# A change to a kernel

A Trainium2 kernel in raw Bass. Each change is traced through the code before it is run; then its result is given, and at the end why.

## The inputs

From the reference program:

~~~python
D_MODEL = 1024
BATCH = 1
SEQ = 512
DEPTH = 1
GRID_W = 64
N_Q_HEADS = 16
N_KV_HEADS = 4
HEAD_DIM = 64
ROPE_THETA = 10000.0
Q_BLOCK = 128
SSD_EXPAND = 2
D_INNER = SSD_EXPAND * D_MODEL
SSD_HEAD_DIM = 64
N_SSD_HEADS = D_INNER // SSD_HEAD_DIM
N_SSD_GROUPS = 4
D_STATE = 128
D_CONV = 5
CHUNK = 128
D_FF = 4 * D_MODEL
EPS = 1e-6
ATTN_Q_DIM = N_Q_HEADS * HEAD_DIM
ATTN_KV_DIM = N_KV_HEADS * HEAD_DIM
CONV_DIM = D_INNER + 2 * N_SSD_GROUPS * D_STATE
D_IN_PROJ = ATTN_Q_DIM + 2 * ATTN_KV_DIM + CONV_DIM + D_INNER + 2 * N_SSD_HEADS + 2 * D_MODEL
DEPTH_2 = 2
N_A = max(1, DEPTH_2 // 2)
N_B = DEPTH_2 - N_A
D_RNN = 1280
RNN_BLOCKS = 10
RNN_BW = D_RNN // RNN_BLOCKS
CONV_WIDTH = 4
LRU_C = 8.0
N_HEADS = 8
QK_NOPE = 128
QK_ROPE = 64
V_DIM = 128
KV_RANK = 256
Q_RANK = 384
ATTN_SCALE = (QK_NOPE + QK_ROPE) ** -0.5
_drawn_inputs = setup_inputs
def setup_inputs(seed=0):
    out = dict(first_inputs(seed))
    for name, value in second_inputs(seed + 1).items():
        if name != "x":
            out[name + "_2"] = value
    return out
def setup_inputs(seed=0):
    import zlib
    import numpy as np
    out = dict(_drawn_inputs(seed))
    spreads = {}
    factors = {'norm1_w': 8.0,
     'norm2_w': 5.822,
     'q_norm_w': 8.0,
     'k_norm_w': 8.0,
     'conv_b': 8.0,
     'ssd_D': 8.0,
     'ssd_norm_w': 8.0,
     'norm_a_2': 4.027,
     'b_rg_2': 8.0,
     'b_ig_2': 8.0,
     'norm_kv_2': 8.0,
     'kv_norm_2': 8.0,
     'norm_b_2': 8.0,
     'q_norm_2': 8.0,
     'final_norm_2': 2.839}
    for name, (base, spread) in spreads.items():
        noise = np.random.default_rng([zlib.crc32(name.encode()), seed]).standard_normal(out[name].shape)
        drawn = base * np.exp(spread * noise) if base else spread * noise
        out[name] = __import__('jax').numpy.asarray(drawn.astype(out[name].dtype))
    for name, factor in factors.items():
        out[name] = (out[name] * factor).astype(out[name].dtype)
    return out
~~~

## The kernel

This version passes the check below. Parts that the changes do not touch are left out, as marked.

~~~python
from contextlib import ExitStack
import concourse.bass as bass
from concourse import mybir
F32 = mybir.dt.float32
F32R = mybir.dt.float32r
BF16 = mybir.dt.bfloat16
ALU = mybir.AluOpType
ACT = mybir.ActivationFunctionType
AX = mybir.AxisListType.X
P = 128
D_MODEL, SEQ = 1024, 512
N_Q, N_KV, HD = 16, 4, 64
D_INNER, N_GROUPS, D_STATE, N_SSD = 2048, 4, 128, 32
D_FF = 4096
D_RNN, RNN_BLOCKS = 1280, 10
N_HEADS, QK_NOPE, QK_ROPE, V_DIM, KV_RANK, Q_RANK = 8, 128, 64, 128, 256, 384
# ... lines 17 to 19 left out
KT = D_MODEL // P
NCH = SEQ // P
PAIRS = D_INNER // P
PPG = PAIRS // N_GROUPS
# ... lines 24 to 26 left out
RT = D_RNN // P
# ... lines 28 to 31 left out
AHEAD = 2
_PRM = [("norm1", KT), ("norm2", KT), ("qn", 1), ("kn", 1), ("cw", 5 * 24), ("cb", 24), ("ssdD", PAIRS),
        ("ssdn", PAIRS), ("na", KT), ("cw2", 4 * RT), ("cb2", RT), ("brg", RT), ("big", RT), ("lam", RT),
        ("nkv", KT), ("kvn", CKT), ("nb", KT), ("qn2", CQT), ("fin", KT), ("bada", 6 * KT), ("c", KT)]
PCOL, _n = {}, 0
for _name, _w in _PRM:
    PCOL[_name] = (_n, _w)
# ... lines 39 to 44 stand in the diff
        nonlocal at
        tiles[name] = (len(tiles), at, blocks)
# ... lines 47 to 70 stand in the diff
        tile(("k", t), KT)
    for c in range(NCH):
# ... lines 73 to 101 left out
    for h in range(N_HEADS):
        tile(("qr", h), CQT)
        tile(("kn", h), CKT)
        tile(("qn", h), CQT)
        tile(("vh", h), CKT)
        tile(("gh", h), KT)
    for m in range(KT):
        tile(("ob", m), KT)
    if at % BPS:
        order.append(("pad", BPS - at % BPS))
# ... lines 112 to 117 stand in the diff
         + [("n2", KT), ("na", KT), ("nkv", KT), ("ckv", CKT), ("cq", CQT), ("fin", KT)])
NORM_AT, STAT_AT, _n = {}, {}, 0
for _j, (_name, _w) in enumerate(NORMS):
    NORM_AT[_name], STAT_AT[_name] = _j, (_n, _w)
# ... lines 122 to 125 left out
def slab_of(name):
    return TILES[name][1] // BPS
LAST_TILE = {}
for _name in TILES:
    _, _at, _b = TILES[_name]
    for _s in range(_at // BPS, (_at + _b - 1) // BPS + 1):
        LAST_TILE[_s] = TILES[_name][0]
class Steps:
    def __init__(self, eng, sem):
        self.eng, self.sem, self.n = eng, sem, 0
    def __call__(self, ins):
        ins.then_inc(self.sem, 1)
        self.n += 1
    def settle(self):
        self.eng.wait_ge(self.sem, self.n)
def build(nc, d):
    with ExitStack() as ctx:
# ... lines 143 to 145 left out
        def sem(name):
            return ctx.enter_context(nc.semaphore(name))
# ... lines 148 to 156 left out
        xF = sb("x_stream", [P, KT, SEQ])
        aH, aL = sb("a_hi", [P, KT, SEQ], F32R), sb("a_lo", [P, KT, SEQ], F32R)
        bH, bL = sb("b_hi", [P, KT, SEQ], F32R), sb("b_lo", [P, KT, SEQ], F32R)
# ... lines 160 to 162 left out
        tbc = sb("dt_bias_and_A_log", [P, 4 * N_SSD])
# ... lines 164 to 169 left out
        def col(name, i=0, n=1):
            a = PCOL[name][0] + i
            return prm[:, a:a + n]
        modc, gain1, gain2 = small[:, 0:48], small[:, 48:56], small[:, 56:64]
        csl, cth, eps = small[:, 64:72], small[:, 72:80], small[:, 80:81]
        w05, cwh, hbr = small[:, 82:98], small[:, 98:242], small[:, 242:262]
        nsp, lt = small[:, 262:272], small[:, 272:312]
# ... lines 177 to 180 left out
        with Arena():
            csB = sb("cs_rows", [P, 4, SEQ])
            Ex = sb("C_decayed", [P, 4, SEQ])
            Dm = sb("M", [P, 4, SEQ])
# ... lines 185 to 188 left out
            CB = [sb(n, [P, SEQ]) for n in ("CB_f", "CB_b")]
            prev = sb("states", [P, 2, 3, P])
            xsF = [sb(f"x_feat{b}", [P, SEQ]) for b in range(2)]
            R2 = 2 * N_SSD
            dtT, csT, aT, wS, decB, dtw = (sb(n, [P, NCH, R2]) for n in ("dt", "cs", "a", "dt_decay", "chunk_decay",
                                                                          "dt_work"))
            dtx = sb("dt_work2", [P, NCH, R2])
# ... lines 196 to 215 left out
        with Arena():
# ... lines 217 to 223 left out
                                  for n in ("knope_hi", "knope_lo", "qnope_hi", "qnope_lo"))
            vm = [sb(f"v_tok{b}", [P, NCH, V_DIM]) for b in range(2)]
# ... lines 226 to 232 stand in the diff
        zth = [t[4][:, :], t[5][:, :]]
        t_yz = [xsF[0][:, :], xsF[1][:, :]]
        s_in, s_x, s_rope, s_x2, s_out = sem("inputs_in"), sem("x_in"), sem("rope_in"), sem("x_again"), sem("out_done")
# ... lines 236 to 242 stand in the diff
        ada_acc, ada_red, mod_ready = sem("ada_added"), sem("ada_reduced"), sem("mod_ready")
        c_th = sem("silu_c")
        sq_ready, stat_mm, std_ready, rstd_ready = sem("square"), sem("square_summed"), sem("std"), sem("rstd")
        nfull = sem("normed")
        hiA, hiB, hiC, hiY, hiK, hiX = (sem(f"hi_{n}") for n in "ABCYKX")
        rdyA, rdyB, rdyC, rdyY, rdyK, rdyX = (sem(f"ready_{n}") for n in "ABCYKX")
        sp_x, sp_e = sem("softplus_arg"), sem("softplus_exp")
# ... lines 250 to 257 stand in the diff
        y_done, y_ev, yz_ready = sem("y_psum"), sem("y_out"), sem("y_gated")
        k_ready, q_ready, fills = sem("k_ready"), sem("q_ready"), sem("fills")
        rope_done = sem("roped")
        qk_done, exp_done, pv_done, o_ev = sem("scores"), sem("probs"), sem("pv"), sem("attn_out")
        mx_done, mx_red, rows_done, row_ready = sem("max_scores"), sem("max_taken"), sem("max_row"), sem("max_row_in_q")
        mrg = sem("merged")
        lam_e, lam_l = sem("lam_exp"), sem("lam_ln")
        c20, rg_th, ig_th, t2_done, xbi_done, s_done, xbs_done = (sem(n) for n in (
            "conv2_first", "rg_tanh", "ig_tanh", "tanh_half", "gated_x", "sqrt_done", "gated_x_scaled"))
        g_th, y2_ready = sem("gate_tanh"), sem("y2_ready")
        ck_x = sem("c_normed")
        kr_ready, kn_hi, qr_ready, qn_hi, gh_th = (sem(n) for n in (
            "krope", "kn_hi", "qrope", "qn_hi", "gate2_tanh"))
        qk2, exp2, pv2, o2, mxd2, mxr2, rows2, row2, yb = (sem(n) for n in (
            "scores2", "probs2", "pv2", "attn2_out", "max2_scores", "max2_taken", "max2_row", "max2_row_in_q", "attn2_gated"))
        fin_ready = sem("final_ready")
        rope2_in = sem("rope2_in")
# ... lines 275 to 286 stand in the diff
        @block.sync
        def _(sp):
            for n, dst in (("prm", prm), ("cst", cst), ("cstb", cstb), ("tb", tbc)):
                src = d[n].partition_broadcast(P) if n == "tb" else d[n]
                sp.dma_start(dst[:, :], src).then_inc(s_in, 16)
            for p in range(KT):
# ... lines 293 to 295 left out
                if p == 1:
                    sp.dma_start(xF[:, :, :], d["x"]).then_inc(s_x, 16)
# ... lines 298 to 301 left out
            for m in range(KT):
                sp.wait_ge(fin_ready, m + 1)
                sp.dma_start(d["out"][m], xF[:, m, :]).then_inc(s_out, 16)
            sp.wait_ge(s_out, 16 * KT)
        @block.gpsimd
        def _(pool):
            for s in range(N_SLABS):
                pool.wait_ge(hi_done, s + 1)
                nc.gpsimd.tensor_tensor(wlo[s % RING][:, :], raw[s % RING][:, :], r32(whi[s % RING][:, :]),
                                        ALU.subtract).then_inc(lo_done, 1)
        @block.scalar
        def _(act):
# ... lines 314 to 316 left out
            def hi_upto(s):
                while state["hi"] <= min(s, N_SLABS - 1):
                    n = state["hi"]
                    act.wait_ge(w_in[n % RING], 16 * (n // RING + 1))
                    if n >= RING:
                        act.wait_ge(gemm_done, LAST_TILE.get(n - RING, 0) + 1)
                    A(whi[n % RING][:, :], raw[n % RING][:, :], ACT.Copy).then_inc(hi_done, 1)
                    state["hi"] += 1
# ... lines 325 to 327 left out
            def square(norm, k, src, scale=1.0):
# ... lines 329 to 331 left out
                A(sq[n % 2][:, :], src, ACT.Square, scale=scale).then_inc(sq_ready, 1)
            def root(norm, scale):
# ... lines 334 to 337 left out
                A(std[:, :], PST[:, :], ACT.Sqrt, bias=eps, scale=scale).then_inc(std_ready, 1)
            act.wait_ge(s_in, 64)
            act.wait_ge(vec_prep, 1)
            A(cth, col("c", 0, KT), ACT.Tanh, scale=0.5).then_inc(c_th, 1)
            act.wait_ge(s_x, 16)
            for k in range(KT):
                square("n1", k, xF[:, k, :])
            root("n1", 1.0 / D_MODEL)
            hi_upto(AHEAD)
            for k in range(KT):
                act.wait_ge(nfull, k + 1)
# ... lines 349 to 375 stand in the diff
            act.wait_ge(cs_sb, 1)
            act.dma_start(d["cs"], csF[:, :]).then_inc(cs_dram, 16)
            act.wait_ge(tot_e, 1)
            A(wS[:, :, :], dtw[:, :, :], ACT.Exp).then_inc(wdec, 1)
            def load_cs(i):
                src = d["cs"].rearrange("(d h) n -> d h n", d=2)[:, 2 * i:2 * i + 2, :]
                act.dma_start(csB[:, :, :].rearrange("p (d h) n -> p d h n", d=2),
# ... lines 383 to 390 stand in the diff
                    act.wait_ge(bt_done, g + 1)
                    A(BT[:, :, :], PM[:, :], ACT.Copy).then_inc(bt_ev, 1)
                act.wait_ge(csb_in, 16 * (i + 1))
# ... lines 394 to 414 stand in the diff
            act.wait_ge(ce_ready, PAIRS)
            act.dma_start(rope1[:, :, :], d["rope1"]).then_inc(s_rope, 16)
            def qk_copy(name, w, j):
                tile_in(name)
                square(name, 0, gb(name)[:, :])
# ... lines 420 to 425 left out
            for c in range(NCH):
                tile_in(("v", c))
                if c == 0:
                    act.wait_ge(y_done, PAIRS)
# ... lines 430 to 433 left out
            def max_row(h):
                act.wait_ge(rows_done, h + 1)
                A(qH[h % 4][HD:HD + 1, :], M[0][0:1, :], ACT.Copy, scale=-1.0).then_inc(row_ready, 1)
            max_row(0)
            for h in range(N_Q):
                u = h // 2
                for c in range(NCH):
# ... lines 441 to 444 left out
                    A(PT[:, c, :], S[n % 2][:, :], ACT.Exp, scale=HD ** -0.5).then_inc(exp_done, 1)
# ... lines 446 to 451 left out
                if h % 2:
                    act.wait_ge(o_ev, h + 1)
                    if u == 0:
                        wait_tile(act, ("so", N_GROUPS - 1, KT - 1))
                    A(bH[:, u, :], t[4 + u % 2][:, :], ACT.Copy).then_inc(hiB, 1)
# ... lines 457 to 464 left out
            for m in range(KT):
# ... lines 466 to 473 left out
                A(cH[:, m, :], t[4 + m % 2][:, :], ACT.Copy, scale=0.5).then_inc(hiC, 1)
# ... lines 475 to 477 left out
            act.dma_start(xF[:, :, :], d["x"]).then_inc(s_x2, 16)
# ... lines 479 to 483 left out
            for k in range(KT):
                act.wait_ge(nfull, KT + k + 1)
                A(aH[:, k, :], t[k % 2][:, :], ACT.Identity, bias=modc[:, 3 * KT + k:3 * KT + k + 1]).then_inc(hiA, 1)
            for f in range(FQ):
                for m in range(KT):
                    n = KT * f + m
                    tile_in(("m1", f, m))
                    if n >= 2:
                        act.wait_ge(rdyB, 24 + n - 1)
                    inc_evac(A(t[2 + n % 2][:, :], gb(("m1", f, m))[:, :], ACT.Relu), ("m1", f, m))
                    wait_evac(act, ("m1", f, m))
                    A(bH[:, m, :], t[2 + n % 2][:, :], ACT.Square).then_inc(hiB, 1)
# ... lines 496 to 504 left out
            def gates(n):
# ... lines 506 to 514 left out
                inc_evac(A(t[4 + n % 2][:, :], gb(("ig", n))[:, :], ACT.Tanh, scale=0.5,
                           bias=hbr[:, RT + n:RT + n + 1]), ("ig", n))
# ... lines 517 to 519 left out
            for n in range(RT):
# ... lines 521 to 523 left out
                A(xacc[n % 2][:, :], gb(("xb", n))[:, :], ACT.Identity, scale=col("cw2", 3 * RT + n),
                  bias=col("cb2", n)).then_inc(c20, 1)
# ... lines 526 to 533 left out
            act.wait_ge(t2_done, RT)
            for n in range(RT):
                if n >= 2:
                    act.wait_ge(xbs_done, n - 1)
                A(t[2 + n % 2][:, :], t2[:, n, :], ACT.Sqrt, scale=-1.0).then_inc(s_done, 1)
            for n in range(RT):
                tile_in(("gt", n))
                A(t[4 + n % 2][:, :], gb(("gt", n))[:, :], ACT.Tanh, scale=0.5).then_inc(g_th, 1)
                act.wait_ge(y2_ready, n + 1)
                dst, ev = (bH[:, n, :], hiB) if n < KT else (yH[:, n - KT, :], hiY)
                A(dst, t[n % 2][:, :], ACT.Copy, scale=0.5).then_inc(ev, 1)
# ... lines 545 to 548 left out
            act.wait_ge(xbs_done, RT)
            act.wait_ge(rdyY, RT - KT)
# ... lines 551 to 555 left out
            for k in range(KT):
                act.wait_ge(nfull, 4 * KT + k + 1)
                A(bH[:, k, :], t[k % 2][:, :], ACT.Copy).then_inc(hiB, 1)
# ... lines 559 to 577 left out
            def head_gemms1(h):
                hi_upto(slab_of(("qn", h)) + AHEAD)
                tile_in(("kn", h))
                A(knH[h % 2][:, :], gb(("kn", h))[:, :], ACT.Copy).then_inc(kn_hi, 1)
                tile_in(("qn", h))
                A(qnH[h % 2][:, :], gb(("qn", h))[:, :], ACT.Copy).then_inc(qn_hi, 1)
            def head_gemms2(h):
                tile_in(("vh", h))
                inc_evac(A(vm[h % 2][:, :, :], gb(("vh", h))[:, :], ACT.Copy), ("vh", h))
                tile_in(("gh", h))
                A(t[4 + h % 2][:, :], gb(("gh", h))[:, :], ACT.Tanh, scale=0.5).then_inc(gh_th, 1)
            def max_row2(h):
                act.wait_ge(rows2, h + 1)
                A(qrH[h % 2][QK_ROPE:QK_ROPE + 1, :], M[0][0:1, :], ACT.Copy, scale=-1.0).then_inc(row2, 1)
# ... lines 592 to 594 left out
            for h in range(N_HEADS):
                for c in range(NCH):
# ... lines 597 to 600 left out
                    A(PT2[:, c, c * P:SEQ], S[n % 2][:, c * P:SEQ], ACT.Exp,
                      scale=(QK_NOPE + QK_ROPE) ** -0.5).then_inc(exp2, 1)
# ... lines 603 to 607 left out
                A(aH[:, h, :], t[2][:, :], ACT.Copy, scale=0.5).then_inc(hiA, 1)
            for m in range(KT):
                hi_upto(slab_of(("ob", m)) + AHEAD)
                wait_evac(act, ("ob", m))
                square("fin", m, xF[:, m, :])
            root("fin", 1.0 / D_MODEL)
        @block.tensor
# ... lines 615 to 623 stand in the diff
                    if n == at or n % BPS == 0:
                        pe.wait_ge(lo_done, n // BPS + 1)
# ... lines 626 to 630 left out
            def feature_tile(name, hi, lo, ready=None):
                start(name)
                blocks = TILES[name][2]
                for k, (b, o) in enumerate(weights(name)):
                    if ready:
                        pe.wait_ge(ready[0], ready[1] + k + 1)
                    ins = split_mm(gb(name)[:, :], whi[b][:, o:o + P], wlo[b][:, o:o + P], hi(k), lo(k), k == 0,
                                   k == blocks - 1)
                ins.then_inc(gemm_done, 1)
            def in_a(k):
                return aH[:, k, :]
            def in_a_lo(k):
# ... lines 643 to 655 left out
            def ada_reduce(src, j):
# ... lines 657 to 659 left out
                for b in range(ADA_W // P):
                    ins = mm(ADA[:, b:b + 1], src[:, b * P:(b + 1) * P], ones[:, 0:1], start=True, stop=True)
                ins.then_inc(ada_red, 1)
            pe.wait_ge(s_in, 64)
# ... lines 664 to 672 stand in the diff
                    b, o = blk[k // 2]
                    o += k % 2 * R2
                    ins = split_mm(gb(name)[:, c * R2:(c + 1) * R2], aH[:, k, c * P:(c + 1) * P],
# ... lines 676 to 683 stand in the diff
                    r = slice(dd * N_SSD, (dd + 1) * N_SSD)
                    mm(STB[:, c * R2 + dd * N_SSD:c * R2 + (dd + 1) * N_SSD], tri, aT[:, c, r], start=True, stop=True)
# ... lines 686 to 695 stand in the diff
                if i:
                    pe.wait_ge(xs_sc, i)
# ... lines 698 to 700 left out
                if pg == 0:
                    pe.wait_ge(conv_done, CONV_AT[("C", g)] + 1)
# ... lines 703 to 707 left out
                    ins.then_inc(bt_done, 1)
                    for c in range(NCH):
# ... lines 710 to 722 stand in the diff
                if i:
                    pe.wait_ge(rec_done, i)
                for c in range(NCH - 1):
# ... lines 726 to 733 stand in the diff
                if i:
                    pe.wait_ge(y_ev, i)
                for hh in range(2):
                    hp = slice(hh * HD, (hh + 1) * HD)
                    for c in range(NCH):
                        w = slice(c * P, (c + 1) * P)
                        out = YP[hp, w]
                        mm(out, XS[2][:, c, hp], Dm[:, hh, w], start=True, stop=False)
                        if c:
                            mm(out, prev[:, 0, c - 1, hp], Ex[:, hh, w], start=False, stop=False)
                        if c < NCH - 1:
# ... lines 745 to 759 stand in the diff
            W2 = KVT * P
            blk = list(weights(("v", 0)))
            for c in range(NCH):
                start(("v", c))
                for k in range(KT):
                    b, o = blk[KVT * k]
                    ins = split_mm(gb(("v", c))[:, 0:W2], aH[:, k, c * P:(c + 1) * P], aL[:, k, c * P:(c + 1) * P],
# ... lines 767 to 802 left out
            pe.wait_ge(y_ev, PAIRS)
# ... lines 804 to 852 left out
            pe.wait_ge(rdyB, 24 + KT * FQ + KT)
            pe.wait_ge(rdyY, RT - KT)
# ... lines 855 to 869 left out
                feature_tile(("qr", h), lambda k: cqH[:, k, :], lambda k: cqL[:, k, :], (rdyK, CKT))
                feature_tile(("kn", h), lambda k: ckH[:, k, :], lambda k: ckL[:, k, :], (rdyK, 0))
                feature_tile(("qn", h), lambda k: cqH[:, k, :], lambda k: cqL[:, k, :])
# ... lines 873 to 927 left out
            feature_tile(("gh", 0), in_b, in_b_lo)
            row_of_max2(0)
            for h in range(N_HEADS):
# ... lines 931 to 933 left out
                wait_evac(pe, ("vh", h))
# ... lines 935 to 940 left out
                    feature_tile(("gh", h + 1), in_b, in_b_lo)
# ... lines 942 to 948 left out
        def _(ve):
# ... lines 950 to 955 left out
            V.tensor_scalar(hbr, prm[:, PCOL["brg"][0]:PCOL["brg"][0] + 2 * RT], 0.5, None, ALU.mult).then_inc(vec_prep, 1)
            V.scalar_tensor_tensor(lt[:, 0:RT], col("lam", 0, RT), -1.0, col("lam", 0, RT), ALU.mult, ALU.min)\
                .then_inc(lam_e, 1)
# ... lines 959 to 963 left out
            def ada_add(p, pieces, into):
# ... lines 965 to 970 left out
                else:
                    ve.wait_ge(ada_acc, p)
                    V.scalar_tensor_tensor(into[:, :], pieces[p % 2][:, :], csl[:, k:k + 1], into[:, :], ALU.mult,
                                           ALU.add).then_inc(ada_acc, 1)
# ... lines 975 to 1010 left out
            def log1p(e, z, z2, p):
                v(V.tensor_scalar(p, e, 2.0, None, ALU.add))
                v.settle()
                v(V.reciprocal(p, p))
                v.settle()
                v(V.scalar_tensor_tensor(z, e, 2.0, p, ALU.mult, ALU.mult))
                v.settle()
                v(V.scalar_tensor_tensor(z2, z, 0.25, z, ALU.mult, ALU.mult))
                v.settle()
                v(V.tensor_scalar(p, z2, 1.0 / (2 * LOG_TERMS + 1), None, ALU.mult))
                v.settle()
                for k in range(LOG_TERMS - 1, 0, -1):
                    v(V.scalar_tensor_tensor(p, p, 1.0 / (2 * k + 1), z2, ALU.add, ALU.mult))
# ... lines 1024 to 1054 stand in the diff
                    s = slice(max(0, sh), SEQ + min(0, sh))
                    ins = V.scalar_tensor_tensor(out[:, o], src[:, s], cwh[:, j * 24 + i:j * 24 + i + 1], out[:, o],
                                                 ALU.mult, ALU.add)
                    if n < 3:
                        v(ins)
                        v.settle()
                    else:
                        inc_evac(ins, name)
                dst = {"xs": xsF, "B": BF, "C": CF}[name[0]][name[1] % 2]
                ve.wait_ge(conv_th, q + 1)
                V.scalar_tensor_tensor(dst[:, :], t[2 + q % 2][:, :], 1.0, out[:, :], ALU.add, ALU.mult)\
                    .then_inc(conv_done, 1)
            def z_gate(i):
                name = ("z", i)
                ve.wait_ge(z_th, i + 1)
# ... lines 1070 to 1094 stand in the diff
                if i:
                    ve.wait_ge(y_done, i)
                xt = XT[:, :].rearrange("p (c h d) -> p c h d", c=NCH, h=2)
                for n, (buf, tab, dd) in enumerate(((XS[0], wS, 0), (XS[1], wS, 1), (XS[2], dtT, 0), (XS[3], dtT, 1))):
                    h0 = dd * N_SSD + 2 * i
# ... lines 1100 to 1112 stand in the diff
                        V.tensor_tensor(buf[:, :].rearrange("p (c l) -> p c l", c=NCH),
                                        STF[:, :].rearrange("p (c l) -> p c l", c=NCH),
                                        tri[:, None, :].broadcast_to([P, NCH, P]), ALU.mult).then_inc(cb_ev, 1)
# ... lines 1116 to 1131 stand in the diff
                for n in (1, 2):
                    v.settle()
                    for dd, slot, src in ((0, n, n - 1), (1, 2 - n, 3 - n)):
                        ps = (STF, STB)[dd]
                        c = n if dd == 0 else 3 - n
                        for hh in range(2):
                            hp = slice(hh * HD, (hh + 1) * HD)
                            h = dd * N_SSD + 2 * i + hh
                            st = ps[:, (c if dd == 0 else c - 1) * P + hh * HD:(c if dd == 0 else c - 1) * P + (hh + 1) * HD]
                            ins = V.scalar_tensor_tensor(prev[:, dd, slot, hp], prev[:, dd, src, hp],
                                                         decB[:, c, h:h + 1], st, ALU.mult, ALU.add)
                            if n == 2 and dd == 1 and hh == 1:
# ... lines 1144 to 1151 stand in the diff
                V.scalar_tensor_tensor(yz, yz, col("ssdD", i), YP[:, :], ALU.mult, ALU.add).then_inc(y_ev, 1)
                ve.wait_ge(y_ev, i + 1)
                V.tensor_tensor(yz, yz, zth[i % 2], ALU.mult).then_inc(yz_ready, 1)
                ve.wait_ge(hiB, i + 1)
# ... lines 1156 to 1164 stand in the diff
            for g in range(N_KV):
                v(V.memset(r32(kH[g][HD:HD + 1, :]), 1.0))
# ... lines 1167 to 1170 left out
            def rotate(name, j, outs, ready):
# ... lines 1172 to 1177 left out
                V.tensor_tensor(t[3][:, :], t[3][:, :], t[2][:, :], ALU.add).then_inc(rope_done, 1)
                ve.wait_ge(rope_done, j + 1)
                inverse(name)
                for hh, (hi, lo) in enumerate(outs):
# ... lines 1182 to 1186 left out
                    V.tensor_tensor(lo[0:HD, :], t[2][0:HD, :], r32(hi[0:HD, :]), ALU.subtract).then_inc(ready, 1)
# ... lines 1188 to 1199 left out
            for h in range(N_Q):
# ... lines 1201 to 1216 left out
                if h % 2:
                    ve.wait_ge(hiB, PAIRS + u + 1)
                    ve.wait_ge(o_ev, h + 1)
                    V.tensor_tensor(bL[:, u, :], at[:, :], r32(bH[:, u, :]), ALU.subtract).then_inc(rdyB, 1)
            for m in range(KT):
# ... lines 1222 to 1234 left out
                V.tensor_tensor(out[:, :], out[:, :], xF[:, m, :], ALU.add).then_inc(mrg, 1)
# ... lines 1236 to 1379 left out
                inc_evac(V.scalar_tensor_tensor(t[4 + h % 2][:, :], t[4 + h % 2][:, :], 1.0, gb(("gh", h))[:, :], ALU.add,
                                                ALU.mult), ("gh", h))
# ... lines 1382 to 1405 left out
def kernel(x, c, w_ada, b_ada, norm1_w, norm2_w, w_in, q_norm_w, k_norm_w, conv_w, conv_b, A_log, dt_bias, ssd_D,
# ... lines 1407 to 1461 left out
    vectors = {
        "norm1": feat(norm1_w), "norm2": feat(norm2_w), "qn": feat(np.tile(arr(q_norm_w).ravel(), P // HD)),
        "kn": feat(np.tile(arr(k_norm_w).ravel(), P // HD)), "cw": feat(conv_w), "cb": feat(conv_b),
# ... lines 1465 to 1476 left out
    half = HD // 2
# ... lines 1478 to 1496 left out
    d["cs"] = nc.dram_tensor("cs_scratch", (2 * N_SSD, SEQ), F32, kind="Internal").ap()
# ... lines 1498 to 1502 left out
~~~

## The check

Each version is built for the chip and then run in the instruction-level simulator with its race detector on. The run must end, and the outputs must be finite and agree with the reference within bounds. A version can fail by a data race, a semaphore race, a deadlock, NaN or inf, wrong values, a read of memory that it has not written, or a refusal by the build. The simulator fills memory that was never written with NaN and refuses most reads of bytes that still belong to an earlier tile.

## Change 1, to the kernel above

~~~diff
--- before.py
+++ after.py
@@ -39,6 +39,18 @@
     _n += _w
 N_PRM = _n
 CONV_TILES = 24
+def between(i):
+    g, pg = i // PPG, i % PPG
+    names = []
+    if i + 1 < PAIRS:
+        names.append(("xs", i + 1))
+    if g + 1 < N_GROUPS and pg >= 2:
+        names.append(("B" if pg == 2 else "C", g + 1))
+    if g:
+        names += [("so", g - 1, m) for m in range(pg * KT // PPG, (pg + 1) * KT // PPG)]
+    if i + 1 < PAIRS:
+        names.append(("z", i + 1))
+    return names
 def plan():
     order, tiles, at = [], {}, 0
     def tile(name, blocks, advance=True):
@@ -47,24 +59,16 @@
         if advance:
             at += blocks
             order.append((name, blocks))
+    tile(("B", 0), KT)
+    tile(("C", 0), KT)
     tile(("dt",), KT // 2)
     order.append(("pad", BPS - KT // 2))
     at += BPS - KT // 2
-    tile(("B", 0), KT)
-    tile(("C", 0), KT)
     tile(("xs", 0), KT)
     tile(("z", 0), KT)
     for i in range(PAIRS):
-        g = i // PPG
-        if i + 1 < PAIRS:
-            if (i + 1) % PPG == 0:
-                tile(("B", g + 1), KT)
-                tile(("C", g + 1), KT)
-            tile(("xs", i + 1), KT)
-            tile(("z", i + 1), KT)
-        if i % PPG == 0 and i:
-            for m in range(KT):
-                tile(("so", g - 1, m), PPG)
+        for name in between(i):
+            tile(name, PPG if name[0] == "so" else KT)
     for m in range(KT):
         tile(("so", N_GROUPS - 1, m), PPG)
     for t in range(KVT):
@@ -112,6 +116,14 @@
         at += BPS - at % BPS
     return tiles, order, at // BPS
 TILES, ORDER, N_SLABS = plan()
+NARROW = ("dt", "B", "C", "xs", "z", "so", "k", "v", "q", "qr", "kn", "qn", "vh", "gh")
+BANK_OF, _used, _turn = {}, [0] * 8, 0
+for _name in TILES:
+    _ring = (0, 1) if _name[0] in NARROW else (0, 1, 3, 4, 5, 6)
+    _b = _ring[_turn % len(_ring)]
+    BANK_OF[_name] = (_b, _used[_b])
+    _used[_b] += 1
+    _turn += 1
 CONV = [n for n in TILES if n[0] in ("B", "C", "xs")]
 CONV_AT = {n: q for q, n in enumerate(CONV)}
 NORMS = ([("n1", KT), ("ssd", PAIRS)] + [(("k", t), 1) for t in range(KVT)] + [(("q", t), 1) for t in range(QT)]
@@ -226,7 +238,7 @@
             PT2 = sb("probs2", [P, NCH, SEQ])
             ckf = PT2[:, 0:CQT, :]
         bank = [ctx.enter_context(nc.psum_tensor(f"bank{i}", [P, SEQ], F32)) for i in range(8)]
-        G, PST = bank[0:2], bank[2]
+        PST = bank[2]
         XT, STF, STB, YP, PM = bank[3:8]
         M, S, OP, DEN = bank[3:5], bank[5:7], bank[7], bank[2]
         ADA = bank[7]
@@ -236,7 +248,7 @@
         w_in = [sem(f"slab_in{b}") for b in range(RING)]
         hi_done, lo_done = sem("slab_hi"), sem("slab_lo")
         gemm_done = sem("tile_done")
-        evac = [sem(f"tile_evacuated{b}") for b in range(2)]
+        evac = [sem(f"tile_evacuated{b}") for b in range(7)]
         v_step, a_step = sem("vector_step"), sem("scalar_step")
         vec_prep = sem("vector_prep")
         ada_in = [sem(f"ada_in{b}") for b in range(2)]
@@ -250,8 +262,8 @@
         a_ready, cs_done, cs_ev, tot_e, cs_sb, cs_dram = (sem(n) for n in ("dt_a", "cs_psum", "cs_tok", "decay_arg",
                                                                            "cs_rows_sb", "cs_rows_dram"))
         wdec, decb = sem("decay_state"), sem("decay_chunk")
-        csb_in, e_ready, d_ready, ed_ready = sem("cs_in"), sem("C_decay"), sem("M_arg"), sem("M_exp")
-        conv0, conv_th, conv_done, z_th = sem("conv_first"), sem("conv_tanh"), sem("conv_done"), sem("z_tanh")
+        csb_in, e_ready, ed_ready = sem("cs_in"), sem("C_decay"), sem("M_exp")
+        conv_th, conv_done, z_th = sem("conv_tanh"), sem("conv_done"), sem("z_tanh")
         xt_done, xs_sc, bt_done, bt_ev, cb_done, cb_ev = (sem(n) for n in ("x_turned", "x_scaled", "B_turned", "B_tok",
                                                                            "CB_psum", "CB_masked"))
         m_ready, ce_ready, st_done, rec_done = sem("M_ready"), sem("CE_ready"), sem("states_psum"), sem("states_run")
@@ -275,12 +287,12 @@
         def wait_tile(eng, name):
             eng.wait_ge(gemm_done, TILES[name][0] + 1)
         def wait_evac(eng, name):
-            n = TILES[name][0]
-            eng.wait_ge(evac[n % 2], n // 2 + 1)
+            b, used = BANK_OF[name]
+            eng.wait_ge(evac[b], used + 1)
         def gb(name):
-            return G[TILES[name][0] % 2]
+            return bank[BANK_OF[name][0]]
         def inc_evac(ins, name):
-            ins.then_inc(evac[TILES[name][0] % 2], 1)
+            ins.then_inc(evac[BANK_OF[name][0]], 1)
         def r32(ap):
             return ap.bitcast(F32)
         block = ctx.enter_context(nc.Block())
@@ -349,27 +361,26 @@
                 A(aH[:, k, :], t[k % 2][:, :], ACT.Identity, bias=modc[:, k:k + 1]).then_inc(hiA, 1)
             def conv_act(name):
                 q = CONV_AT[name]
-                i = {"xs": name[1], "B": 16 + name[1], "C": 20 + name[1]}[name[0]]
                 tile_in(name)
+                wait_evac(act, name)
                 if q >= 2:
                     act.wait_ge(conv_done, q - 1)
-                A(t[q % 2][:, :], gb(name)[:, :], ACT.Identity, scale=cwh[:, 2 * 24 + i:2 * 24 + i + 1],
-                  bias=cwh[:, 5 * 24 + i:5 * 24 + i + 1]).then_inc(conv0, 1)
-                wait_evac(act, name)
                 A(t[2 + q % 2][:, :], t[q % 2][:, :], ACT.Tanh).then_inc(conv_th, 1)
             def z_act(i):
                 tile_in(("z", i))
                 if i >= 2:
                     act.wait_ge(yz_ready, i - 1)
                 A(zth[i % 2], gb(("z", i))[:, :], ACT.Tanh, scale=0.5).then_inc(z_th, 1)
+            conv_act(("B", 0))
+            conv_act(("C", 0))
             tile_in(("dt",))
             act.wait_ge(sp_x, 1)
             A(dtw[:, :, :], dtw[:, :, :], ACT.Exp).then_inc(sp_e, 1)
             A(tbc[:, R2:2 * R2], tbc[:, R2:2 * R2], ACT.Exp).then_inc(sp_e, 1)
             act.wait_ge(lam_e, 1)
             A(lt[:, RT:2 * RT], lt[:, 0:RT], ACT.Exp).then_inc(lam_l, 1)
-            conv_act(("B", 0))
-            conv_act(("C", 0))
+            conv_act(("xs", 0))
+            z_act(0)
             act.wait_ge(cs_done, 1)
             A(csF[:, :], YP[0:R2, :], ACT.Copy).then_inc(cs_sb, 1)
             A(decB[:, :, :], STF[:, 0:NCH * R2], ACT.Exp).then_inc(decb, 1)
@@ -383,8 +394,6 @@
                               src.partition_broadcast(P)).then_inc(csb_in, 16)
             act.wait_ge(cs_dram, 16)
             load_cs(0)
-            conv_act(("xs", 0))
-            z_act(0)
             for i in range(PAIRS):
                 g = i // PPG
                 if i % PPG == 0:
@@ -394,21 +403,27 @@
                 if i:
                     act.wait_ge(y_done, i)
                 A(Ex[:, :, :], csB[:, :, :], ACT.Exp).then_inc(e_ready, 1)
-                act.wait_ge(d_ready, i + 1)
-                A(Dm[:, :, :], Dm[:, :, :], ACT.Exp).then_inc(ed_ready, 1)
+                for r in range(4):
+                    h = (r // 2) * N_SSD + 2 * i + r % 2
+                    for c in range(NCH):
+                        w = slice(c * P, (c + 1) * P)
+                        ins = A(Dm[:, r, w], csB[:, r, w], ACT.Exp, bias=csT[:, c, h:h + 1])
+                    if r % 2:
+                        ins.then_inc(ed_ready, 1)
                 if i + 1 < PAIRS:
                     act.wait_ge(e_ready, i + 1)
+                    act.wait_ge(ed_ready, 2 * (i + 1))
                     load_cs(i + 1)
-                    if (i + 1) % PPG == 0:
-                        conv_act(("B", g + 1))
-                        conv_act(("C", g + 1))
-                    conv_act(("xs", i + 1))
-                    z_act(i + 1)
+                for name in between(i):
+                    if name[0] == "z":
+                        z_act(i + 1)
+                    elif name[0] == "so":
+                        hi_upto(slab_of(name) + AHEAD)
+                    else:
+                        conv_act(name)
                 act.wait_ge(yz_ready, i + 1)
                 square("ssd", i, t_yz[i % 2], 0.5)
                 A(bH[:, i % KT, :], t_yz[i % 2], ACT.Copy, scale=w05[:, i:i + 1]).then_inc(hiB, 1)
-                if i % PPG == 0 and i:
-                    hi_upto(slab_of(("so", g - 1, KT - 1)))
             hi_upto(slab_of(("so", N_GROUPS - 1, KT - 1)) + AHEAD)
             root("ssd", 1.0 / D_INNER)
             act.wait_ge(y_done, PAIRS)
@@ -615,9 +630,9 @@
         def _(pe):
             mm = nc.tensor.matmul
             def start(name):
-                n = TILES[name][0]
-                if n >= 2:
-                    pe.wait_ge(evac[n % 2], n // 2)
+                b, used = BANK_OF[name]
+                if used:
+                    pe.wait_ge(evac[b], used)
             def weights(name):
                 _, at, blocks = TILES[name]
                 for n in range(at, at + blocks):
@@ -664,9 +679,10 @@
             for k in range(KT):
                 stat("n1", k)
             ada_reduce(acc, 0)
+            for n in (("B", 0), ("C", 0)):
+                feature_tile(n, in_a, in_a_lo, (rdyA, 0))
             name = ("dt",)
-            for k in range(KT):
-                pe.wait_ge(rdyA, k + 1)
+            start(name)
             blk = list(weights(name))
             for c in range(NCH):
                 for k in range(KT):
@@ -676,8 +692,8 @@
                                    aL[:, k, c * P:(c + 1) * P], whi[b][:, o:o + R2], wlo[b][:, o:o + R2], k == 0,
                                    k == KT - 1)
             ins.then_inc(gemm_done, 1)
-            for n in (("B", 0), ("C", 0)):
-                feature_tile(n, in_a, in_a_lo)
+            feature_tile(("xs", 0), in_a, in_a_lo)
+            feature_tile(("z", 0), in_a, in_a_lo)
             pe.wait_ge(a_ready, 1)
             for c in range(NCH):
                 for dd, tri in ((0, trif), (1, trib)):
@@ -686,10 +702,14 @@
                     mm(YP[r, c * P:(c + 1) * P], aT[:, c, r], tri, start=True, stop=True)
                 ins = mm(STF[:, c * R2:(c + 1) * R2], ones, aT[:, c, :], start=True, stop=True)
             ins.then_inc(cs_done, 1)
-            feature_tile(("xs", 0), in_a, in_a_lo)
-            feature_tile(("z", 0), in_a, in_a_lo)
             pe.wait_ge(decb, 1)
             pe.wait_ge(tot_e, 1)
+            def mixer_tile(name):
+                if name[0] != "so":
+                    feature_tile(name, in_a, in_a_lo)
+                    return
+                half = name[1] % 2 * PPG
+                feature_tile(name, lambda k: bH[:, half + k, :], lambda k: bL[:, half + k, :], (rdyB, PPG * name[1]))
             for i in range(PAIRS):
                 g, pg = i // PPG, i % PPG
                 pe.wait_ge(conv_done, CONV_AT[("xs", i)] + 1)
@@ -710,13 +730,11 @@
                         w = slice(c * P, (c + 1) * P)
                         ins = mm(STF[:, w], BF[g % 2][:, w], CF[g % 2][:, w], start=True, stop=True)
                     ins.then_inc(cb_done, 1)
+                names = between(i)
+                if i + 1 < PAIRS:
+                    mixer_tile(names.pop(0))
                 if i:
                     stat("ssd", i - 1)
-                if i + 1 < PAIRS:
-                    if (i + 1) % PPG == 0:
-                        feature_tile(("B", g + 1), in_a, in_a_lo)
-                        feature_tile(("C", g + 1), in_a, in_a_lo)
-                    feature_tile(("xs", i + 1), in_a, in_a_lo)
                 pe.wait_ge(xs_sc, i + 1)
                 pe.wait_ge(bt_ev, g + 1)
                 pe.wait_ge(cb_ev, 2 * (g + 1))
@@ -726,8 +744,8 @@
                     mm(STF[:, c * P:(c + 1) * P], BT[:, c, :], XS[0][:, c, :], start=True, stop=True)
                     ins = mm(STB[:, c * P:(c + 1) * P], BT[:, c + 1, :], XS[1][:, c + 1, :], start=True, stop=True)
                 ins.then_inc(st_done, 1)
-                if i + 1 < PAIRS:
-                    feature_tile(("z", i + 1), in_a, in_a_lo)
+                for name in names:
+                    mixer_tile(name)
                 pe.wait_ge(m_ready, 2 * (i + 1))
                 pe.wait_ge(ce_ready, i + 1)
                 pe.wait_ge(rec_done, i + 1)
@@ -745,15 +763,9 @@
                             mm(out, prev[:, 1, c, hp], Ex[:, 2 + hh, w], start=False, stop=False)
                         ins = mm(out, XS[3][:, c, hp], Dm[:, 2 + hh, w], start=False, stop=True)
                 ins.then_inc(y_done, 1)
-                if pg == 0 and i:
-                    for m in range(KT):
-                        feature_tile(("so", g - 1, m), lambda k: bH[:, (g - 1) % 2 * PPG + k, :],
-                                     lambda k: bL[:, (g - 1) % 2 * PPG + k, :], (rdyB, PPG * (g - 1)))
             stat("ssd", PAIRS - 1)
-            g = N_GROUPS
             for m in range(KT):
-                feature_tile(("so", g - 1, m), lambda k: bH[:, (g - 1) % 2 * PPG + k, :],
-                             lambda k: bL[:, (g - 1) % 2 * PPG + k, :], (rdyB, PPG * (g - 1)))
+                mixer_tile(("so", N_GROUPS - 1, m))
             for j in range(KVT):
                 feature_tile(("k", j), in_a, in_a_lo)
                 stat(("k", j), 0, blk64)
@@ -1024,31 +1036,14 @@
                     v.settle()
                 v(V.scalar_tensor_tensor(p, p, 1.0, z, ALU.add, ALU.mult))
                 v.settle()
-            name = ("dt",)
-            wait_tile(ve, name)
-            psum = gb(name)[:, 0:NCH * R2].rearrange("p (c r) -> p c r", c=NCH)
-            bias = tbc[:, None, 0:R2].broadcast_to([P, NCH, R2])
-            inc_evac(V.tensor_tensor(dtT[:, :, :], psum, bias, ALU.add), name)
-            wait_evac(ve, name)
-            V.scalar_tensor_tensor(dtw[:, :, :], dtT[:, :, :], -1.0, dtT[:, :, :], ALU.mult, ALU.min).then_inc(sp_x, 1)
-            ve.wait_ge(sp_e, 1)
-            log1p(dtw[:, :, :], decB[:, :, :], dtx[:, :, :], wS[:, :, :])
-            v(V.scalar_tensor_tensor(dtT[:, :, :], dtT[:, :, :], 0.0, wS[:, :, :], ALU.max, ALU.add))
-            v.settle()
-            ve.wait_ge(sp_e, 2)
-            V.scalar_tensor_tensor(aT[:, :, :], dtT[:, :, :], -1.0, tbc[:, None, R2:2 * R2].broadcast_to([P, NCH, R2]),
-                                   ALU.mult, ALU.mult).then_inc(a_ready, 1)
-            ve.wait_ge(lam_l, 1)
-            e, lp = lt[:, RT:2 * RT], lt[:, 2 * RT:3 * RT]
-            log1p(e, lt[:, 3 * RT:4 * RT], lt[:, 0:RT], lp)
-            v(V.scalar_tensor_tensor(e, col("lam", 0, RT), 0.0, lp, ALU.min, ALU.subtract))
-            v.settle()
-            V.tensor_scalar(nsp, e, 2.0, None, ALU.mult).then_inc(lam_e, 1)
             def conv(name):
                 q = CONV_AT[name]
                 i = {"xs": name[1], "B": 16 + name[1], "C": 20 + name[1]}[name[0]]
                 out, src = t[q % 2], gb(name)
-                ve.wait_ge(conv0, q + 1)
+                wait_tile(ve, name)
+                v(V.tensor_scalar(out[:, :], src[:, :], cwh[:, 2 * 24 + i:2 * 24 + i + 1],
+                                  cwh[:, 5 * 24 + i:5 * 24 + i + 1], ALU.mult, ALU.add))
+                v.settle()
                 for n, j in enumerate((0, 1, 3, 4)):
                     sh = j - 2
                     o = slice(max(0, -sh), SEQ - max(0, sh))
@@ -1070,25 +1065,44 @@
                 inc_evac(V.scalar_tensor_tensor(zth[i % 2], zth[i % 2], 1.0, gb(name)[:, :], ALU.add, ALU.mult), name)
             conv(("B", 0))
             conv(("C", 0))
+            name = ("dt",)
+            wait_tile(ve, name)
+            psum = gb(name)[:, 0:NCH * R2].rearrange("p (c r) -> p c r", c=NCH)
+            bias = tbc[:, None, 0:R2].broadcast_to([P, NCH, R2])
+            inc_evac(V.tensor_tensor(dtT[:, :, :], psum, bias, ALU.add), name)
+            wait_evac(ve, name)
+            V.scalar_tensor_tensor(dtw[:, :, :], dtT[:, :, :], -1.0, dtT[:, :, :], ALU.mult, ALU.min).then_inc(sp_x, 1)
+            ve.wait_ge(sp_e, 1)
+            log1p(dtw[:, :, :], decB[:, :, :], dtx[:, :, :], wS[:, :, :])
+            v(V.scalar_tensor_tensor(dtT[:, :, :], dtT[:, :, :], 0.0, wS[:, :, :], ALU.max, ALU.add))
+            v.settle()
+            ve.wait_ge(sp_e, 2)
+            V.scalar_tensor_tensor(aT[:, :, :], dtT[:, :, :], -1.0, tbc[:, None, R2:2 * R2].broadcast_to([P, NCH, R2]),
+                                   ALU.mult, ALU.mult).then_inc(a_ready, 1)
+            ve.wait_ge(lam_l, 1)
+            e, lp = lt[:, RT:2 * RT], lt[:, 2 * RT:3 * RT]
+            log1p(e, lt[:, 3 * RT:4 * RT], lt[:, 0:RT], lp)
+            v(V.scalar_tensor_tensor(e, col("lam", 0, RT), 0.0, lp, ALU.min, ALU.subtract))
+            v.settle()
+            V.tensor_scalar(nsp, e, 2.0, None, ALU.mult).then_inc(lam_e, 1)
+            conv(("xs", 0))
+            z_gate(0)
             ve.wait_ge(cs_done, 1)
-            v(V.tensor_copy(csT[:, :, :], STB[:, 0:NCH * R2]))
+            v(V.tensor_scalar(csT[:, :, :], STB[:, 0:NCH * R2], -1.0, None, ALU.mult))
             v.settle()
             ve.wait_ge(decb, 1)
             V.tensor_tensor(dtw[:, :, :], STF[:, 0:NCH * R2].rearrange("p (c r) -> p c r", c=NCH), csT[:, :, :],
-                            ALU.subtract).then_inc(tot_e, 1)
-            conv(("xs", 0))
-            z_gate(0)
+                            ALU.add).then_inc(tot_e, 1)
             ve.wait_ge(wdec, 1)
             v(V.tensor_tensor(wS[:, :, :], wS[:, :, :], dtT[:, :, :], ALU.mult))
             v.settle()
-            def so_evac(g):
-                for m in range(KT):
-                    name = ("so", g, m)
-                    wait_tile(ve, name)
-                    if g == 0:
-                        inc_evac(V.tensor_copy(xF[:, m, :], gb(name)[:, :]), name)
-                    else:
-                        inc_evac(V.tensor_tensor(xF[:, m, :], xF[:, m, :], gb(name)[:, :], ALU.add), name)
+            def so_evac(name):
+                _, g, m = name
+                wait_tile(ve, name)
+                if g == 0:
+                    inc_evac(V.tensor_copy(xF[:, m, :], gb(name)[:, :]), name)
+                else:
+                    inc_evac(V.tensor_tensor(xF[:, m, :], xF[:, m, :], gb(name)[:, :], ALU.add), name)
             for i in range(PAIRS):
                 g, pg = i // PPG, i % PPG
                 ve.wait_ge(xt_done, i + 1)
@@ -1100,13 +1114,6 @@
                     ins = V.tensor_tensor(buf[:, :, :].rearrange("p c (h d) -> p c h d", h=2), xt,
                                           tab[:, :, h0:h0 + 2, None].broadcast_to([P, NCH, 2, HD]), ALU.mult)
                 ins.then_inc(xs_sc, 1)
-                ve.wait_ge(csb_in, 16 * (i + 1))
-                for r in range(4):
-                    h = (r // 2) * N_SSD + 2 * i + r % 2
-                    for c in range(NCH):
-                        w = slice(c * P, (c + 1) * P)
-                        ins = V.tensor_scalar(Dm[:, r, w], csB[:, r, w], csT[:, c, h:h + 1], 0.0, ALU.subtract, ALU.min)
-                ins.then_inc(d_ready, 1)
                 if pg == 0:
                     ve.wait_ge(cb_done, g + 1)
                     for buf, tri in zip(CB, (trif, trib)):
@@ -1116,16 +1123,15 @@
                 ve.wait_ge(e_ready, i + 1)
                 V.tensor_tensor(Ex[:, :, :], Ex[:, :, :], CF[g % 2][:, None, :].broadcast_to([P, 4, SEQ]), ALU.mult)\
                     .then_inc(ce_ready, 1)
+                names = between(i)
                 if i + 1 < PAIRS:
-                    if (i + 1) % PPG == 0:
-                        conv(("B", g + 1))
-                        conv(("C", g + 1))
-                    conv(("xs", i + 1))
-                ve.wait_ge(ed_ready, i + 1)
+                    conv(names.pop(0))
                 ve.wait_ge(cb_ev, 2 * (g + 1))
                 for dd in range(2):
-                    V.tensor_tensor(Dm[:, 2 * dd:2 * dd + 2, :], Dm[:, 2 * dd:2 * dd + 2, :],
-                                    CB[dd][:, None, :].broadcast_to([P, 2, SEQ]), ALU.mult).then_inc(m_ready, 1)
+                    ve.wait_ge(ed_ready, 2 * i + dd + 1)
+                    V.scalar_tensor_tensor(Dm[:, 2 * dd:2 * dd + 2, :], Dm[:, 2 * dd:2 * dd + 2, :], 1.0,
+                                           CB[dd][:, None, :].broadcast_to([P, 2, SEQ]), ALU.min, ALU.mult)\
+                        .then_inc(m_ready, 1)
                 ve.wait_ge(st_done, i + 1)
                 v(V.tensor_copy(prev[:, 0, 0, :], STF[:, 0:P]))
                 v(V.tensor_copy(prev[:, 1, 2, :], STB[:, 2 * P:3 * P]))
@@ -1144,8 +1150,13 @@
                                 ins.then_inc(rec_done, 1)
                             else:
                                 v(ins)
-                if i + 1 < PAIRS:
-                    z_gate(i + 1)
+                for name in names:
+                    if name[0] == "z":
+                        z_gate(i + 1)
+                    elif name[0] == "so":
+                        so_evac(name)
+                    else:
+                        conv(name)
                 ve.wait_ge(y_done, i + 1)
                 wait_evac(ve, ("z", i))
                 yz = t_yz[i % 2]
@@ -1156,9 +1167,8 @@
                 ve.wait_ge(yz_ready, i + 1)
                 V.scalar_tensor_tensor(bL[:, i % KT, :], yz, w05[:, i:i + 1], r32(bH[:, i % KT, :]), ALU.mult,
                                        ALU.subtract).then_inc(rdyB, 1)
-                if pg == 0 and i:
-                    so_evac(g - 1)
-            so_evac(N_GROUPS - 1)
+            for m in range(KT):
+                so_evac(("so", N_GROUPS - 1, m))
             ve.wait_ge(std_ready, NORM_AT["ssd"] + 1)
             V.reciprocal(rs_ssd[:, :], std[:, :]).then_inc(rstd_ready, 1)
             v(V.memset(vv[:, :, :, HD:P], 1.0))
~~~

### Trace

1. Hunks, in order.
   - `between(i)` is new, and `plan()` is reordered to B0, C0, dt, xs0, z0, then `between(i)`. The `so` tiles spread two per pair.
   - `BANK_OF` is new: narrow tiles use banks 0 and 1, others use 0, 1, 3, 4, 5, 6. `evac` grows to 7 semaphores. `G`, `d_ready` and `conv0` go.
   - `start`, `wait_evac`, `gb` and `inc_evac` go by bank.
   - ACT: the first conv tap leaves. `Dm` is now exp(csB + csT) without a clamp, and `load_cs` waits on `ed_ready`.
   - PE: dt comes after B0 and C0, and xs0/z0 precede the cumulative sums. `mixer_tile` is new, and `names` is split around the state matmuls.
   - DVE: takes the first conv tap, stores csT negated, applies min 1 in the `Dm` multiply, and runs `so_evac` per tile.

2. Do the three streams agree on tile order? For i=2, `between` gives xs3, B1, z3. For i=3 it gives xs4, C1, z4. For i=4 it gives xs5, so(0,0), so(0,1), z5. For i=15 it gives so(2,6), so(2,7). PE and DVE pop the first name only under `i + 1 < PAIRS`, so i=15 keeps both. ACT walks the same list. The `gemm_done` indices therefore match the issue order.

3. Bank semaphores. A tile waits `evac[b] >= used`, and a reader waits `used+1`. Each bank's next tile starts only after the previous evacuation, so increments on one `evac[b]` are serial even when ACT and DVE alternate. B0, C0, dt, xs0, z0 take banks 0,1,0,1,0. dt is the third tile and gets an added `start(name)`, which waits for B0's evacuation.

4. Could the new bank use deadlock? At i=4, xs5 follows z5's predecessors. so(0,0) needs z4 evacuated, done by `z_gate(4)` in DVE trip 3. so(0,1) needs xs5 evacuated by `conv`, before the state work. z5 needs so(0,0), evacuated right after the recurrence. At i=2, ACT stops in `conv_act(B1)` for DVE, whose `ed_ready` waits were met earlier in that ACT trip. PE's states need `xs_sc` and earlier events only. No cycle appears. `hi_upto(slab_of(name)+AHEAD)` waits on slab n-RING. RING's value is left out. With a ring of at least 3 it names a tile earlier than `name`.

5. `bH`/`bL` lifetime under the spread `so`. so(0,m) reads slots 0..3 during i=4..7, with waits `rdyB >= 1..4`. Slot 0 is rewritten at i=8 after `yz_ready` 9, which follows `y_done` 9, after PE's so(0,7). so(1) reads 4..7 during i=8..11, and those slots are rewritten from i=12. so(2) reads 0..3 while 4..7 are written. so(3) is guarded by `wait_tile(act, ("so", N_GROUPS - 1, KT - 1))`. Order holds.

6. Does the conv change leave `t` exposed? DVE now writes `t[q%2]` from PSUM after `wait_tile`, with v and settle before the taps. ACT's Tanh waits `wait_evac`, incremented by the fourth tap. The prior Tanh on that slot was awaited by `conv_th`. ACT's `t[2+q%2]` write waits `conv_done >= q-1`. At q=0, `t[0]` was read by ACT for `aH`. PE's B0 needs all eight `rdyA`; the lines that raise it are left out, but they produce `aL` from `aH`. BF and CF for group 1 use slot 1, and C1 is now the later conv, so the wait on `CONV_AT[("C", g)] + 1` covers B1 too.

7. Early section. ACT runs B0, C0, the dt exponentials, lam, xs0, z0, then cs. DVE follows the same order, and PE places xs0 and z0 before `a_ready`. DVE reaches `a_ready` before xs0's conv, so no wait points backward. `log1p` uses `decB` as scratch before `cs_done` lets ACT write it.

8. `Dm` path. ACT's write follows `y_done >= i`, so PE has finished the old `Dm`. `csT` reaches ACT through `tot_e`, posted after the settle. `ed_ready` rises twice per trip: DVE waits 1 and 2 at i=0, 31 and 32 at i=15. ScalarE is strict FIFO by the Trainium skill's ScalarE/PSUM queue statements, and the increment sits on the last of eight instructions. `load_cs(i+1)` waits `2*(i+1)`, so both readers of `csB` are done.

9. Sign. csT is -cs, so the exponent is cs_row - cs_col. `dtw` = total + csT, correct. Where CB is unmasked the exponent is at most 0 and min 1 changes nothing of weight. The bias is a [P,1] fp32 operand, which the activation takes.

10. Is overflow harmful? In masked positions the exponent is positive. With `norm1_w` times 8, dt can be large, and 128 steps can pass 88, giving +inf. The Trainium skill's activation page has +Inf as an ordinary result for exp. DVE then applies min 1, giving 1, times the masked 0, giving 0. No inf times 0 occurs, because min comes first. `Dm` reaches PE only after `m_ready`. An intermediate +inf does exist; the stated check names finite outputs, though a stricter intermediate test would object.

11. Wide tiles on banks 3 to 6. After the first attention, PE itself waited for exp and max consumers before the last PV, so reuse follows those reads. Before the second attention, the scores need normalised and roped values derived from the tiles' evacuations. Hidden lines carry some of these waits. The wide ring excludes banks 2 and 7, used by statistics and OP. At the narrow-to-wide switch parity gives a different bank. Semaphores grow by 3 net.

12. DVE operand legality. `tensor_scalar(csT, STB, -1.0)` has one PSUM input and an SBUF output. It keeps the 3-D against flat form with equal counts of 256. `scalar_tensor_tensor` on Dm and CB is all SBUF.

13. Forecast. No certain fault was found. The riskiest new access is the unclamped exponential into `Dm`, closed by `ALU.min, ALU.mult` before PE reads it. What remains is a test on intermediate infinities. The forecast is a pass.

Verdict before the run: it passes the check (chance of passing: 71 in 100).

### Result

The version produced NaN or inf.

~~~text
NonfiniteError: dt.float32@cs_rows_set:[[2048, 128], [1, 128]]_acted has 7164 nonfinite elements, 43.7255859375%
~~~

## Trying a fix

Step 10 found this fault: 7164 of the 16384 elements of one exponential over a `cs_rows` block are nonfinite, and the check rejects them before `ALU.min` runs. A repair must clamp the argument before `ACT.Exp`, which can stay on ScalarE.

~~~diff
--- before.py
+++ after.py
@@ -263,5 +263,5 @@
                                                                            "cs_rows_sb", "cs_rows_dram"))
         wdec, decb = sem("decay_state"), sem("decay_chunk")
-        csb_in, e_ready, ed_ready = sem("cs_in"), sem("C_decay"), sem("M_exp")
+        csb_in, e_ready, d_ready, ed_ready = sem("cs_in"), sem("C_decay"), sem("M_arg"), sem("M_exp")
         conv_th, conv_done, z_th = sem("conv_tanh"), sem("conv_done"), sem("z_tanh")
         xt_done, xs_sc, bt_done, bt_ev, cb_done, cb_ev = (sem(n) for n in ("x_turned", "x_scaled", "B_turned", "B_tok",
@@ -408,7 +408,9 @@
                     for c in range(NCH):
                         w = slice(c * P, (c + 1) * P)
-                        ins = A(Dm[:, r, w], csB[:, r, w], ACT.Exp, bias=csT[:, c, h:h + 1])
-                    if r % 2:
-                        ins.then_inc(ed_ready, 1)
+                        ins = A(Dm[:, r, w], csB[:, r, w], ACT.Relu, scale=-1.0, bias=csT[:, c, h:h + 1])
+                ins.then_inc(d_ready, 1)
+                act.wait_ge(d_ready, i + 1)
+                for dd in range(2):
+                    A(Dm[:, 2 * dd:2 * dd + 2, :], Dm[:, 2 * dd:2 * dd + 2, :], ACT.Exp, scale=-1.0).then_inc(ed_ready, 1)
                 if i + 1 < PAIRS:
                     act.wait_ge(e_ready, i + 1)
@@ -1089,9 +1091,9 @@
             z_gate(0)
             ve.wait_ge(cs_done, 1)
-            v(V.tensor_scalar(csT[:, :, :], STB[:, 0:NCH * R2], -1.0, None, ALU.mult))
+            v(V.tensor_copy(csT[:, :, :], STB[:, 0:NCH * R2]))
             v.settle()
             ve.wait_ge(decb, 1)
             V.tensor_tensor(dtw[:, :, :], STF[:, 0:NCH * R2].rearrange("p (c r) -> p c r", c=NCH), csT[:, :, :],
-                            ALU.add).then_inc(tot_e, 1)
+                            ALU.subtract).then_inc(tot_e, 1)
             ve.wait_ge(wdec, 1)
             v(V.tensor_tensor(wS[:, :, :], wS[:, :, :], dtT[:, :, :], ALU.mult))
~~~

`Relu` of `csT - csB`, then `Exp` with scale -1, equals the exponential of the difference capped at 0, so every value lies in 0 to 1. `csT` is positive again and `tot_e` subtracts accordingly. `d_ready` orders the in-place exponential; `ed_ready` still rises twice per trip and still protects `csB`. One more semaphore is needed. The remaining risk is a race or wrong value elsewhere in the reordered mixer or the wide banks, hidden by the early stop. Chance of passing: 79 in 100.

The patched version passed the check.

The run confirms that a finite exponential satisfies the check; the patched version was not run on a chip. The patch cures the fault that the check reports: the exponential no longer forms an infinity in `Dm`. "must clamp the argument" is too narrow: any step before the exponential that keeps the masked arguments finite and from overflowing, such as masking them first with a finite value, would do if it leaves the kept side unchanged. It gives up the negated `csT` and the early first `ed_ready`, which now follows all sixteen `Relu` instructions, and adds two `Exp` passes. `ALU.min` with 1.0 is now redundant; no run tested a hunk alone.

## Why change 1 failed

The deciding rule is the check's "NaN or inf": it applies to an activation's own result (`_acted` in the message), here that of `ACT.Exp`, not to the final outputs alone. Before the change, `ALU.subtract, ALU.min` against 0.0 capped the argument ahead of the exponential, on the masked side too.

On a chip, min(inf, 1) × 0 should be 0 before PE reads `Dm`, so likely only the checker objects.

The trace in hindsight. Step 10 derived the event, "128 steps can pass 88, giving +inf", then dismissed it because "the stated check names finite outputs". The check also lists "NaN or inf" as a failure by itself, without limiting it to the outputs. The removed `ALU.min` with 0.0 before the Exp, beside inputs scaled by 8, showed what the old order protected. Step 13 then ranked this as a residue instead of the first fault.

Step 4's "xs5 follows z5's predecessors" is garbled: the order is z4, xs5, so(0,0), so(0,1), z5. Its bank waits come out right all the same. Step 9's sign holds, and the patched version keeps the same difference with `csT` positive again.

To carry over. When a clamp moves from before an exponential to after it, make sure that the exponential cannot overflow on the masked elements either, since this check rejects an infinity in an intermediate result even if a later min and a zero mask would remove it.
